# A change to a kernel

A Trainium2 kernel in Tile. Each change is traced through the code before it is run; then its result is given, and at the end why.

## The inputs

From the reference program:

~~~python
D_MODEL = 1024
BATCH = 1
SEQ = 2048
DEPTH = 1
CHUNK = 64
D_MIX = D_MODEL
D_ATT = D_MIX // 2
N_ATT_HEADS = 8
ATT_HEAD_DIM = D_ATT // N_ATT_HEADS
LEFT_CHUNKS = 8
BAND = (LEFT_CHUNKS + 1) * CHUNK
REL_CLIP = 128
D_GLA_V = D_MIX - D_ATT
N_GLA_HEADS = 4
D_GLA_K = D_GLA_V // 2
GLA_HEAD_K = D_GLA_K // N_GLA_HEADS
GLA_HEAD_V = D_GLA_V // N_GLA_HEADS
GLA_LOW_RANK = 16
GLA_TAU = 16.0
D_PLE = 256
LN_EPS = 1e-5
RMS_EPS = 1e-6
DEEPNORM_ALPHA = (2.0 * DEPTH) ** 0.25
DEEPNORM_BETA = (8.0 * DEPTH) ** -0.25
D_IN_PROJ = 4 * D_ATT + 2 * D_GLA_K + 2 * D_GLA_V + GLA_LOW_RANK
kernel_name = "hymba_chunked_attn_gla_deepnorm"
_first_inputs = setup_inputs
_narrow_inputs = setup_inputs
~~~

The reference program's inputs, by name, type and shape:

~~~text
x: float32 [1, 2048, 1024]
p: float32 [1, 1, 2048, 256]
ln_in_g: float32 [1024]
ln_in_b: float32 [1024]
w_in: float32 [1, 1024, 3600]
w_gla_gate: float32 [1, 16, 256]
b_gla_gate: float32 [1, 256]
rel_bias: float32 [1, 8, 257]
gla_norm_g: float32 [1, 4, 128]
w_out: float32 [1, 1024, 1024]
w_ple: float32 [1, 256, 1024]
w_ple_gate: float32 [1, 1024, 1024]
b_ple_gate: float32 [1, 1024]
ln_g: float32 [1, 1024]
ln_b: float32 [1, 1024]
~~~

## The kernel

This version passes the check below. Parts that the changes do not touch are left out, as marked.

~~~python
import heapq
from contextlib import ExitStack
import numpy as np
import concourse.bacc as bacc
import concourse.bass as bass
import concourse.tile as tile
from concourse import mybir
from concourse._compat import with_exitstack
from concourse.bass_utils import run_bass_kernel_spmd
import concourse._compat as _compat
def _quiet(msg, *args, **kwargs):
    kwargs.pop("level", None)
_compat.warn_once_per_call_stack = _quiet
_compat.log.warn_once_per_call_stack = _quiet
try:
    bass.log.warn_once_per_call_stack = _quiet
except Exception:
    pass
F32 = mybir.dt.float32
F32R = mybir.dt.float32r
I32 = mybir.dt.int32
AF = mybir.ActivationFunctionType
OP = mybir.AluOpType
AX = mybir.AxisListType
NEG = -1e30
ALPHA = 2.0 ** 0.25
NU = 61
DELAY = 1
LN_EPS = 1e-5
RMS_EPS = 1e-6
TAU_INV = 1.0 / 16.0
QSCALE = 0.125
# ... lines 33 to 48 left out
):
    nc = tc.nc
    seq = x.shape[0]
    NSB = seq // 1024
    base = ctx.enter_context(tc.tile_pool(name="base", bufs=1))
    pool_w = ctx.enter_context(tc.tile_pool(name="pool_w", bufs=8))
    pool_r = ctx.enter_context(tc.tile_pool(name="pool_r", bufs=2))
    pool_u = ctx.enter_context(tc.tile_pool(name="pool_u", bufs=NU))
    pool_p = ctx.enter_context(tc.tile_pool(name="pool_p", bufs=5))
    pool_t = ctx.enter_context(tc.tile_pool(name="pool_t", bufs=4))
    small = ctx.enter_context(tc.tile_pool(name="small", bufs=4))
    dram = ctx.enter_context(tc.tile_pool(name="dram", bufs=1, space=bass.MemoryType.DRAM))
    pproj = ctx.enter_context(tc.tile_pool(name="pproj", bufs=2, space=bass.MemoryType.PSUM))
    ptp = ctx.enter_context(tc.tile_pool(name="ptp", bufs=1, space=bass.MemoryType.PSUM))
    def U(name, dt=F32):
        return pool_u.tile([128, 512], dt, name=name, tag="u")
# ... lines 65 to 68 left out
    def defer(n, fn, heap=pend):
        clock["n"] += 1
        heapq.heappush(heap, (clock["t"] + n, clock["n"], fn))
    def run_pend(limit, heap=pend):
        while heap and heap[0][0] <= limit:
            heapq.heappop(heap)[2]()
    def step(sd):
        try:
            w = next(sd["gen"])
            sd["due"] += (1 if w is None else w) * sd["scale"]
            sd["done"] += 1
            if sd["done"] == sd["limit"]:
                sd["over"] = True
        except StopIteration:
            sd["over"] = True
    def tick():
        clock["t"] += 1
        run_pend(clock["t"])
        run_pend(clock["t"], lazy)
        for sd in list(sides):
            while not sd["over"] and sd["due"] <= clock["t"]:
                step(sd)
    def set_side(gen, scale=1.0, delay=0.0, limit=None, carry=False):
        sides.append({"gen": gen, "scale": scale, "due": clock["t"] + 1 + delay, "done": 0,
                      "limit": limit, "over": False, "carry": carry})
    def end_sides(every=False):
        for sd in list(sides):
            while not sd["over"] and (every or not sd["carry"]):
                step(sd)
        sides[:] = [sd for sd in sides if not sd["over"]]
    def end_pend():
        run_pend(1 << 60)
# ... lines 101 to 103 left out
    ident = base.tile([128, 128], F32, name="ident")
    anti = base.tile([128, 128], F32, name="anti")
# ... lines 106 to 110 left out
    vecs = base.tile([128, 30], F32, name="vecs")
# ... lines 112 to 114 left out
    hbpg = base.tile([128, 8], F32, name="hbpg")
    nc.vector.tensor_scalar(hbpg, vecs[:, 16:24], 0.5, None, op0=OP.mult)
    nhalf = base.tile([128, 8], F32, name="nhalf")
    nc.vector.memset(nhalf, -0.5)
    state = [[base.tile([128, 128], F32, name=f"st{s}_{i}") for i in range(2)] for s in range(2)]
    for s in range(2):
        nc.vector.memset(state[s][0], 0.0)
    wgt = base.tile([128, 256], F32R, name="wgt")
    def copy_split(src, hi, lo, lo_eng):
        nc.vector.tensor_copy(hi, src)
        lo_eng.tensor_tensor(lo, src, hi.bitcast(F32), op=OP.subtract)
    def rstd_of(var, eps, n):
        v1 = small.tile([128, 4], F32, name="v1")
        nc.vector.tensor_scalar(v1[:, :n], var, eps, None, op0=OP.add)
        r = small.tile([128, 4], F32, name="rstd")
        nc.gpsimd.tensor_tensor(r[:, :n], v1[:, :n], nhalf[:, :n], op=OP.pow)
        return r
    def x_load(sb, g, blocks=range(4)):
        xs = []
        for b in blocks:
            t0 = sb * 1024 + g * 512 + b * 128
            xs.append([U("x"), U("x")])
            for hf in range(2):
                nc.sync.dma_start(xs[-1][hf], x[t0:t0 + 128, hf * 512:(hf + 1) * 512])
        return xs
    def pair_stat(sts):
        mv = small.tile([128, 2, 2], F32, name="bmv2")
        for b, st in enumerate(sts):
            nc.vector.bn_aggr(mv[:, b, :], st)
        return mv, rstd_of(mv[:, :, 1], LN_EPS, 2)
    def pair_nm(mv, r):
        nm = small.tile([128, 2], F32, name="nmr2")
        nc.vector.scalar_tensor_tensor(nm, mv[:, :, 0], -1.0, r[:, 0:2], op0=OP.mult, op1=OP.mult)
        return nm
    def x_stat(xs, blocks):
        sts = []
        for b in blocks:
            st = small.tile([128, 2, 6], F32, name="bst")
            for i, h in enumerate(xs[b]):
                nc.vector.bn_stats(st[:, i, :], h)
            sts.append(st)
            yield
        mr = pair_stat(sts)
        yield
        nm = pair_nm(*mr)
        yield mr[1], nm
    def x_half(t, r, nm, b, eng):
        if eng is nc.scalar:
            nc.scalar.activation(t, t, AF.Identity, bias=nm[:, b:b + 1], scale=r[:, b:b + 1])
        else:
            eng.tensor_scalar(t, t, r[:, b:b + 1], nm[:, b:b + 1], op0=OP.mult, op1=OP.add)
    def x_norm(xs, on_act=False):
        for b in range(4):
            st = small.tile([128, 2, 6], F32, name="bst")
            for i, h in enumerate(xs[b]):
                nc.vector.bn_stats(st[:, i, :], h)
            mv = small.tile([128, 2], F32, name="bmv")
# ... lines 172 to 174 left out
            if on_act:
                nm = small.tile([128, 1], F32, name="nmr")
# ... lines 177 to 183 left out
    def ln_T(g, xs, pst, blocks=range(4)):
        c0 = blocks[0] * 128
        c = slice(c0, c0 + 128 * len(blocks))
        for k in range(8):
            ps = pst()
            for b in blocks:
                nc.tensor.transpose(ps[:, b * 128:(b + 1) * 128],
                                    xs[b][k // 4][:, (k % 4) * 128:(k % 4 + 1) * 128], ident)
            t = U("t")
# ... lines 193 to 196 left out
            copy_split(t[:, c], hT_hi[k][g][:, c], hT_lo[k][g][:, c],
                       nc.vector if k % 2 or len(blocks) < 4 else nc.gpsimd)
            yield
    order = []
    wt = {}
    def w_tile(pool, dt, i, name, tag="w"):
        n = order[i].shape[1] * order[i].shape[2]
        return pool.tile([128, 1088], dt, name=name, tag=tag)[:, 0:n].rearrange(
            "p (k c) -> p k c", c=order[i].shape[2])
    def w_load(i, pool=pool_r, tag="r"):
        if i >= len(order) or i in wt:
            return
        wt[i] = w_tile(pool, F32, i, "wraw", tag)
        nc.sync.dma_start(wt[i], order[i])
    def w_split(i, part=None):
        if i not in wt or isinstance(wt[i], tuple) and len(wt[i]) == 2:
            return
        if part != "lo":
            raw = wt[i]
            hi = w_tile(pool_w, F32R, i, "whi")
            if part == "act":
                nc.scalar.activation(hi, raw, AF.Copy)
            else:
                nc.vector.tensor_copy(hi, raw)
            wt[i] = (raw, hi, None)
        if part in (None, "lo"):
            raw, hi, _ = wt[i]
            lo = w_tile(pool_w, F32R, i, "wlo")
            nc.gpsimd.tensor_tensor(lo, raw, hi.bitcast(F32), op=OP.subtract)
            wt[i] = (hi, lo)
    def w_next(i):
        w_split(i)
        w_load(i + 2)
    def w_done(i):
        del wt[i]
        defer(DELAY, lambda: w_next(i + 4), lazy)
    def gemm(i, ks, c0, rhs, evac, last, cols=slice(0, 512), ps=None, lo_last=False):
        w_split(i)
        hi, lo = wt[i]
        if ps is None:
            ps = pproj.tile([128, 512], F32, name="proj")
# ... lines 238 to 242 left out
        for k, l, m in sum(job, []):
            nc.tensor.matmul(ps[:, cols], lhsT=l[:, c0 + k, :], rhs=rhs(k)[m][:, cols],
                             start=(j == 0), stop=(j == n - 1))
            j += 1
# ... lines 247 to 250 left out
        if evac:
            defer(1, lambda: evac(ps))
    def h_rhs(g):
        return lambda k: (hT_hi[k][g], hT_lo[k][g])
    AQ, AK, AV, AG, GQ, GK, GV, GG = 0, 4, 8, 12, 16, 18, 20, 24
    for sb in range(NSB):
# ... lines 257 to 266 left out
    def take(n):
        c = cur[0]
        cur[0] += n
        return list(range(c, c + n))
    def load_rows():
        rows = []
        for i in range(2):
            for hf in range(2):
                t = pool_p.tile([128, 640], F32, name="rows", tag="p")
                nc.sync.dma_start(t[:, 0:512], bass.AP(
                    tensor=lnrow.tensor, offset=lnrow.offset + i * 1024 + hf * 512,
                    ap=[[0, 128], [1, 512]]))
                rows.append(t[:, 0:512])
        return rows
    def ln_store(sb, g, b, hf, y, rows, eng, mul=None):
        (mul or nc.vector).tensor_tensor(y, y, rows[hf], op=OP.mult)
        eng.tensor_tensor(y, y, rows[2 + hf], op=OP.add)
        ln_put(sb, g, b, hf, y)
    def ln_put(sb, g, b, hf, y):
        t0 = sb * 1024 + g * 512 + b * 128
        nc.sync.dma_start(out[t0:t0 + 128, hf * 512:(hf + 1) * 512], y)
    def ln_out(sb, g, rows, ys, pst):
        for b in range(4):
            st = small.tile([128, 2, 6], F32, name="bst")
            pss = []
            for hf in range(2):
                ps = pst()
                for k in range(4):
                    nc.tensor.transpose(ps[:, k * 128:(k + 1) * 128],
                                        ys[hf * 4 + k][:, b * 128:(b + 1) * 128], ident)
                nc.vector.bn_stats(st[:, hf, :], ps)
                pss.append(ps)
                yield
            mv = small.tile([128, 2], F32, name="bmv")
            nc.vector.bn_aggr(mv, st)
            nm = small.tile([128, 1], F32, name="nmu")
# ... lines 303 to 309 left out
            for hf in range(2):
                nc.vector.scalar_tensor_tensor(y[hf], y[hf], r[:, 0:1], rows[hf],
                                               op0=OP.mult, op1=OP.mult)
                nc.gpsimd.tensor_tensor(y[hf], y[hf], rows[2 + hf], op=OP.add)
                ln_put(sb, g, b, hf, y[hf])
            yield
    def ln_last(sb, g, rows, ys, pst):
        st = [small.tile([128, 8, 6], F32, name="bst8") for _ in range(4)]
        y = [[U("ysb"), U("ysb")] for _ in range(4)]
        pss = {}
        def part(b, ks, ps):
            c = lambda k: slice(k % 4 * 128, k % 4 * 128 + 128)
            for k in ks:
                nc.tensor.transpose(ps[:, c(k)], ys[k][:, b * 128:(b + 1) * 128], ident)
            for k in ks:
                nc.vector.bn_stats(st[b][:, k, :], ps[:, c(k)])
        sc = {}
        def scale(b0):
            mv, r = pair_stat(st[b0:b0 + 2])
            nm = pair_nm(mv, r)
            for b in range(2):
                sc[b0 + b] = mv[:, b, 0:1], r[:, b:b + 1], nm[:, b:b + 1]
        def fin(b, hf, eng, mul=None):
            src = pss[b] if hf else y[b][0]
            nc.scalar.activation(y[b][hf], src, AF.Identity, bias=sc[b][2], scale=sc[b][1])
            ln_store(sb, g, b, hf, y[b][hf], rows, eng, mul)
        def fin_v(b, hf):
            src = pss[b] if hf else y[b][0]
            t = y[b][hf]
            nc.vector.scalar_tensor_tensor(t, src, sc[b][0], rows[hf], op0=OP.subtract, op1=OP.mult)
            nc.vector.scalar_tensor_tensor(t, t, sc[b][1], rows[2 + hf], op0=OP.mult, op1=OP.add)
            ln_put(sb, g, b, hf, t)
        for b in range(4):
            ps = pst(0)
            part(b, range(4), ps)
            nc.scalar.activation(y[b][0], ps, AF.Copy)
            yield 3
        yield 2
# ... lines 348 to 356 left out
        yield 3
        fin(0, 1, nc.gpsimd)
        fin(0, 0, nc.gpsimd)
        yield 1
        for b in range(2, 4):
            pss[b] = pst(b - 2)
            part(b, range(4, 6), pss[b])
        fin(1, 0, nc.gpsimd, nc.gpsimd)
        yield 3.5
        fin(1, 1, nc.gpsimd)
        yield 2
        for b in range(2, 4):
# ... lines 369 to 373 left out
        for b in range(2, 4):
            fin_v(b, 1)
            fin(b, 0, nc.gpsimd)
    def silu_evac(ps, k, g, first):
        t = U("t")
        nc.scalar.activation(t, ps, AF.Tanh, scale=0.5)
        if first:
            mix[k][g] = U("mix")
            nc.vector.scalar_tensor_tensor(mix[k][g], t, 1.0, ps, op0=OP.add, op1=OP.mult)
        else:
            nc.vector.scalar_tensor_tensor(t, t, 1.0, ps, op0=OP.add, op1=OP.mult)
            nc.vector.scalar_tensor_tensor(mix[k][g], t, 0.5, mix[k][g], op0=OP.mult, op1=OP.mult)
    Fd = dram.tile([8, 128, 768], F32, name="relrows")
    khist = dram.tile([4, 2, 128, 512], F32, name="khist")
    vhist = dram.tile([4, 2, 128, 512], F32, name="vhist")
    def rel_load():
        ext = pool_t.tile([128, 6, 256], F32, name="ext", tag="t").rearrange("p a b -> p (a b)")[0:8, 0:768]
        nc.sync.dma_start(ext[:, 511:767], relr[:, 0:256])
        return ext
    def rel_rows(ext):
        nc.vector.memset(ext[:, 767:768], 0.0)
        nc.vector.tensor_copy(ext[:, 0:511], ext[:, 511:512].to_broadcast([8, 511]))
        nc.scalar.dma_start(Fd, ext[:, None, :].to_broadcast([8, 128, 768]))
    def gla_phase(sb):
        es = ExitStack()
        gps = es.enter_context(tc.tile_pool(name="glaps", bufs=1, space=bass.MemoryType.PSUM))
        glrT = [U("glrT", F32R), U("glrT", F32R)]
        for t in glrT:
            nc.gpsimd.memset(t.bitcast(F32), 0.0)
        antib = anti.bitcast(I32)[:, None, :].to_broadcast([128, 2, 128])
        att = []
        ps_tp = lambda: ptp.tile([128, 512], F32, name="tp")
        ps_kv = lambda: gps.tile([128, 512], F32, name="kvp")
        ins = {}
        def ev_q(u):
            def ev(ps):
                ins[u, "q"] = U("gq")
                nc.scalar.activation(ins[u, "q"], ps, AF.Copy, scale=QSCALE)
            return ev
        def ev_k(u):
            def ev(ps):
                ins[u, "k"] = U("gk")
                nc.scalar.activation(ins[u, "k"], ps, AF.Copy)
            return ev
        def gemm_v(i, u, b0, lo_last=False, last=False):
# ... lines 419 to 422 left out
            W = [wt[i + n] if nw > 256 else [t.rearrange("p (k a) c -> p k (a c)", a=2) for t in wt[i + n]]
# ... lines 424 to 429 left out
            for b in (b0, b0 + 1):
                if nw > 256 or b == b0:
                    ps = pproj.tile([128, 512], F32, name="proj")
                c0 = 0 if nw > 256 else b % 2 * 256
                job = [[(k, hT_hi, 0), (k, hT_lo, 0), (k, hT_hi, 1)] for k in range(8)]
                if lo_last:
                    job = [x[:2] for x in job] + [x[2:] for x in job]
                job = sum(job, [])
                for n, (k, h, m) in enumerate(job):
                    nc.tensor.matmul(ps[:, c0:c0 + nw], lhsT=h[k][g][:, b * 128:(b + 1) * 128],
                                     rhs=W[k // 4][m][:, k % 4, :], start=(n == 0), stop=(n == 23))
                    j += 1
                    if j % 8 == 0:
                        tick()
                if nw > 256:
                    defer(1, lambda ps=ps, b=b: ev_vg(ps, u, b))
            if last:
                w_done(i)
                w_done(i + 1)
            if nw == 256:
                v = ins[u, "v"][b0 // 2].rearrange("p b c -> p (b c)")
                defer(1, lambda: nc.scalar.activation(v, ps, AF.Copy))
        def ev_vg(ps, u, b):
            v, gl = ins[u, "v"][b // 2][:, b % 2, :], ins[u, "g"]
            nc.scalar.activation(v, ps[:, 0:256], AF.Copy)
            nc.scalar.activation(gl[:, b * 16:b * 16 + 16], ps[:, 256:272], AF.Copy)
            if b == 3:
                defer(3, lambda: ev_g(u % 2, gl))
        def ev_g(g, gl):
            p2 = ps_kv()
            for b in range(4):
                nc.tensor.transpose(p2[0:16, b * 128:(b + 1) * 128], gl[:, b * 16:b * 16 + 16], ident)
            hl = glrT[g]
            nc.scalar.activation(hl[0:16, :], p2[0:16, :], AF.Copy)
            nc.scalar.activation(hl[64:80, :], p2[0:16, :], AF.Copy)
            nc.vector.tensor_tensor(hl[32:48, :], p2[0:16, :], hl[0:16, :].bitcast(F32), op=OP.subtract)
        def state_split(s, i):
            for h in range(2):
                r, c = slice(64 * h, 64 * h + 64), slice(128 * h, 128 * h + 128)
                copy_split(state[s][i][r, :], sd[i][0][r, c], sd[i][1][r, c], nc.vector)
        def unit(s, g):
            u = 2 * s + g
            q, k = ins.pop((u, "q")), ins.pop((u, "k"))
            v = ins.pop((u, "v"))
            eL, en, L, qf, qn, kf, kd, qp = (U(n) for n in ("eL", "en", "L", "qf", "qn", "kf", "kd", "qp"))
            c8 = lambda t: t.rearrange("p (c t) -> p c t", t=64)
            c42 = lambda t: t.rearrange("p (b c t) -> p b c t", c=2, t=64)
            z = ps_kv()
            nc.tensor.matmul(z, lhsT=wgt[:, s * 128:(s + 1) * 128], rhs=glrT[g], start=True, stop=True)
            bg = bgate[:, s:s + 1]
            yield 1
            nc.scalar.activation(eL, z, AF.Abs, bias=bg)
            nc.scalar.activation(eL, eL, AF.Exp, scale=-1.0)
            vh = [U("gvh", F32R).rearrange("p (b c) -> p b c", c=256) for _ in range(2)]
            vl = [U("gvl", F32R).rearrange("p (b c) -> p b c", c=256) for _ in range(2)]
            for i in range(2):
                copy_split(v[i], vh[i], vl[i], nc.gpsimd)
            nc.vector.tensor_scalar(en, z, bg, 0.0, op0=OP.add, op1=OP.min)
            yield 2
            nc.scalar.activation(eL, eL, AF.Ln, bias=1.0)
            yield 2.2
            nc.vector.tensor_tensor(en, en, eL, op=OP.subtract)
            nc.vector.tensor_tensor_scan(L, mask, en, 0.0, OP.mult, OP.add)
            yield 1.5
            nc.scalar.activation(eL, L, AF.Exp, scale=TAU_INV)
            nc.scalar.activation(en, L, AF.Exp, scale=-TAU_INV)
            Le = c42(L)[:, :, :, 63]
            W = small.tile([128, 4, 2], F32, name="W")
            nc.vector.tensor_tensor(W[:, :, 0], Le[:, :, 0], Le[:, :, 1], op=OP.add)
            nc.vector.tensor_copy(W[:, :, 1], Le[:, :, 1])
            dA = small.tile([128, 4, 2], F32, name="dA")
            yield 1.2
            kn = pool_t.tile([128, 6, 256], F32, name="kn", tag="t").rearrange(
                "p a b -> p (a b)")[:, 0:768].rearrange("p (b a t) -> p b a t", b=4, a=3)
            nc.gpsimd.tensor_tensor(c42(kd), W[:, :, :, None].to_broadcast([128, 4, 2, 64]), c42(L),
                                    op=OP.subtract)
            nc.vector.tensor_tensor(kn[:, :, 1, :], Le[:, :, 0:1].to_broadcast([128, 4, 64]),
                                    c42(L)[:, :, 0, :], op=OP.subtract)
            nc.scalar.activation(dA[:, :, 0], W[:, :, 0], AF.Exp, scale=TAU_INV)
            nc.scalar.activation(dA[:, :, 1], Le[:, :, 0], AF.Exp, scale=TAU_INV)
            nc.vector.tensor_tensor(qf, q, eL, op=OP.mult)
            yield 1.5
            nc.scalar.activation(kn[:, :, 1, :], kn[:, :, 1, :], AF.Exp, scale=TAU_INV)
            nc.scalar.activation(kd, kd, AF.Exp, scale=TAU_INV)
            nc.vector.tensor_tensor(kn[:, :, 0:3:2, :], c42(k), c42(en), op=OP.mult)
            nc.gpsimd.tensor_tensor(qn, q, en, op=OP.mult)
            yield 1.5
            nc.vector.tensor_tensor(kn[:, :, 1, :], kn[:, :, 1, :], c42(k)[:, :, 0, :], op=OP.mult)
            nc.vector.tensor_tensor(kd, kd, k, op=OP.mult)
            nc.gpsimd.tensor_tensor(kf, k, eL, op=OP.mult)
            yield 1.5
            nc.vector.tensor_copy(c42(qp)[:, :, 0, :], c42(qf)[:, :, 0, :])
            nc.vector.tensor_tensor(c42(qp)[:, :, 1, :], c42(qf)[:, :, 1, :],
                                    dA[:, :, 1:2].to_broadcast([128, 4, 64]), op=OP.mult)
            qs = U("qsh", F32R), U("qsl", F32R)
            copy_split(qp, *qs, nc.gpsimd)
            if g == 0:
                state_split(s, 0)
            p2 = ps_kv()
            for b in range(4):
                nc.tensor.transpose(p2[:, b * 128:(b + 1) * 128], kd[:, b * 128:(b + 1) * 128], ident)
            kdT = U("kdTh", F32R), U("kdTl", F32R)
            nc.scalar.activation(kdT[0], p2, AF.Copy)
            nc.vector.tensor_tensor(kdT[1], p2, kdT[0].bitcast(F32), op=OP.subtract)
            yield 2
            def scores(bp):
                CN = [gps.tile([128, 4, 128], F32, name=f"CN{h}") for h in range(2)]
                for bb in range(2):
                    b = 2 * bp + bb
                    for a in range(2):
                        for h in range(2):
                            r = slice(64 * h, 64 * h + 64)
                            t0 = b * 128 + a * 64
                            nc.tensor.matmul(CN[h][:, bb, a * 64:a * 64 + 64],
                                             lhsT=kn[r, b, a:a + 2, :].rearrange("p a t -> p (a t)"),
                                             rhs=qf[r, t0:t0 + 64], start=True, stop=True)
                    for h in range(2):
                        r = slice(64 * h, 64 * h + 64)
                        nc.tensor.matmul(CN[h][:, 2 + bb, :], lhsT=kf[r, b * 128:(b + 1) * 128],
                                         rhs=qn[r, b * 128:(b + 1) * 128], start=True, stop=True)
                for h in range(2):
                    A = att[bp][:, h]
                    nc.scalar.activation(A[0:64], CN[h][0:64, 0:2], AF.Copy)
                    nc.scalar.activation(A[64:128, :, 64:128], CN[h][64:128, 0:2, 64:128], AF.Copy)
                    nc.vector.copy_predicated(A, antib, CN[h][:, 2:4])
            def mid(bp):
                for bb in range(2):
                    b = 2 * bp + bb
                    so, sn = state[s][b % 2], state[s][(b + 1) % 2]
                    kvp = ps_kv()[:, 0:256]
                    for m, (i, w) in enumerate(((0, vh), (0, vl), (1, vh))):
                        nc.tensor.matmul(kvp, lhsT=kdT[i][:, b * 128:(b + 1) * 128], rhs=w[bp][:, bb, :],
                                         start=(m == 0), stop=(m == 2))
                    sh, sl = sd[b % 2]
                    for m, (i, w) in enumerate(((0, sh), (0, sl), (1, sh))):
                        nc.tensor.matmul(O[bp][:, 2 * bb:2 * bb + 2, :].rearrange("p h d -> p (h d)"),
                                         lhsT=qs[i][:, b * 128:(b + 1) * 128], rhs=w, start=(m == 0), stop=False)
                    for h in range(2):
                        nc.tensor.matmul(O[bp][:, 2 * bb + h, :], lhsT=att[bp][:, h, bb, :],
                                         rhs=v[bp][:, bb, h * 128:(h + 1) * 128], start=False, stop=(h == 1))
                    for h in range(2):
                        r = slice(64 * h, 64 * h + 64)
                        nc.vector.scalar_tensor_tensor(sn[r, :], so[r, :], dA[r, b, 0:1],
                                                       kvp[r, h * 128:(h + 1) * 128], op0=OP.mult, op1=OP.add)
                    if g == 0 or b < 3:
                        state_split(s, (b + 1) % 2)
                    yield
            scores(0)
            yield 1.5
            scores(1)
            yield 1.5
            O = [gps.tile([128, 4, 128], F32, name=f"O{h}") for h in range(2)]
            for bp in range(2):
                yield from mid(bp)
            set_side(tail(s, g, O), carry=True)
        def tail(s, g, O):
            sq = [U(f"sq{h}").rearrange("p (b d) -> p b d", b=4) for h in range(2)]
            for h in range(2):
                nc.scalar.activation(sq[h], O[h], AF.Square)
            yield 2
            rs = []
            for h in range(2):
                ss = small.tile([128, 4], F32, name="ss")
                nc.vector.tensor_reduce(ss, sq[h], axis=AX.X, op=OP.add)
                nc.vector.tensor_scalar(ss, ss, 1.0 / 128.0, None, op0=OP.mult)
                rs.append(rstd_of(ss, RMS_EPS, 4))
            yield 3
            for h in range(2):
# ... lines 598 to 600 left out
            for h in range(2):
                p2 = gps.tile([128, 4, 128], F32, name=f"O{h}").rearrange("p a b -> p (a b)")
                for b in range(4):
                    nc.tensor.transpose(p2[:, b * 128:(b + 1) * 128], sq[b // 2][:, b % 2 * 2 + h, :], ident)
                mix[4 + 2 * s + h][g] = U("mix")
                nc.scalar.activation(mix[4 + 2 * s + h][g], p2, AF.Copy,
                                     scale=gnorm[:, 2 * s + h:2 * s + h + 1])
                yield 2
# ... lines 609 to 611 left out
        def four(idx, s, g):
            u = 2 * s + g
            for b0 in (0, 2):
                gemm_v(idx[0], u, b0, last=(g == 1 and b0 == 2))
            gemm(idx[2], 8, 0, h_rhs(g), ev_q(u), g == 1)
            gemm(idx[3], 8, 0, h_rhs(g), ev_k(u), g == 1)
        def head(idx):
            names = ("O0", "O1", "tp")
            n = [0]
            def bank():
                n[0] += 1
                m = names[n[0] % 3]
                return ps_tp() if m == "tp" else gps.tile([128, 4, 128], F32, name=m).rearrange(
                    "p a b -> p (a b)")
            pss = [gps.tile([128, 4, 128], F32, name=f"CN{i}").rearrange("p a b -> p (a b)")
                    for i in range(2)]
            lo, hi = slice(0, 256), slice(256, 512)
            E = mybir.EngineType
            xs = edge["x0"]
            def side():
# ... lines 632 to 641 left out
                for r in (0, 32, 64):
                    r = slice(r, r + 16)
                    nc.vector.tensor_copy(wgt[r, :], wgr[r, :])
                nc.vector.tensor_tensor(wgt[r, :], wgr[r, :], wgt[r, :].bitcast(F32), op=OP.subtract)
# ... lines 646 to 648 left out
            with tc.manual_schedule(engines={E.DVE, E.Activation, E.Pool}):
# ... lines 650 to 654 left out
                w_split(0, "lo")
                for hf, b, eng in ((0, 0, nc.scalar), (0, 1, nc.vector), (1, 0, nc.vector), (1, 1, nc.scalar)):
                    x_half(xs[b][hf], *v, b, eng)
                w_split(1, "act")
                w_split(1, "lo")
                for _ in ln_T(0, xs, bank, range(0, 2)):
                    pass
                w_split(2, "act")
                w_split(2, "lo")
                for v in x_stat(xs, (2, 3)):
                    pass
                w_split(3, "act")
                for hf, b, eng in ((0, 0, nc.scalar), (0, 1, nc.vector), (1, 0, nc.vector), (1, 1, nc.scalar)):
                    x_half(xs[2 + b][hf], *v, b, eng)
                w_split(3, "lo")
                w_load(4)
                w_load(5)
                set_side(side(), delay=8, scale=0.9)
                gemm_v(idx[0], 0, 0, True)
                for m in (2, 3):
                    gemm(idx[m], 8, 0, h_rhs(0), None, False, lo, pss[m - 2], True)
                gemm_v(idx[0], 0, 2)
                for m in (2, 3):
                    gemm(idx[m], 8, 0, h_rhs(0), (ev_q, ev_k)[m - 2](0), False, hi, pss[m - 2])
                end_sides()
                end_pend()
        turn = [0]
        def ps_any():
            turn[0] += 1
            return gps.tile([128, 4, 128], F32, name=("CN0", "CN1", "O0", "O1")[turn[0] % 4]).rearrange(
                "p a b -> p (a b)")
        yield ps_any
        if sb:
            four(a, 0, 0)
        else:
            head(a)
        mask = U("smask")
        nc.gpsimd.memset(mask, 1.0)
        nc.gpsimd.memset(mask.rearrange("p (c t) -> p c t", t=64)[:, :, 0:1], 0.0)
        sd = []
        for i in range(2):
            t = U("sd", F32R)
            nc.gpsimd.memset(t.bitcast(F32), 0.0)
            sd.append((t[:, 0:256], t[:, 256:512]))
            t = U(f"att{i}")
            nc.gpsimd.memset(t, 0.0)
            att.append(t.rearrange("p (h b t) -> p h b t", h=2, b=2))
        end_sides()
        end_pend()
        set_side(unit(0, 0))
        four(a, 0, 1)
        end_sides()
        end_pend()
        set_side(unit(0, 1))
        four(b4, 1, 0)
        end_sides()
        end_pend()
        set_side(unit(1, 0))
        four(b4, 1, 1)
        end_sides()
        end_pend()
        set_side(unit(1, 1))
        for n in range(2):
            for g in range(2):
                gemm(gg[n], 8, 0, h_rhs(g),
                     lambda ps, n=n, g=g: silu_evac(ps, 4 + n, g, False), g == 1)
        end_sides()
        end_pend()
        def close():
            end_sides(True)
            es.close()
        edge["close"] = close
    def attn_phase(sb):
        es = ExitStack()
        aps = None
        Q = {}
        K = {}
        V = {}
        def ev_q(pr, g):
            def ev(ps):
                qh = [U("qh", F32R), U("qh", F32R)]
                ql = [U("ql", F32R), U("ql", F32R)]
                for h in range(2):
                    r = slice(64 * h, 64 * h + 64)
                    for d in (h, 1 - h):
                        o = slice(64 * d, 64 * d + 64)
                        nc.scalar.activation(qh[h][o, :], ps[r, :], AF.Copy, scale=QSCALE)
                    for d in (h, 1 - h):
                        o = slice(64 * d, 64 * d + 64)
                        nc.vector.scalar_tensor_tensor(ql[h][o, :], ps[r, :], QSCALE,
                                                       qh[h][r, :].bitcast(F32),
# ... lines 746 to 748 left out
        def ev_k(pr, g):
            def ev(ps):
                for h in range(2):
                    K[pr, g, h] = t = U("k", F32R)
                    r = slice(64 * h, 64 * h + 64)
                    o = slice(64 - 64 * h, 128 - 64 * h)
                    nc.scalar.activation(t[r, :], ps[r, :], AF.Copy)
                    nc.vector.tensor_tensor(t[o, :], ps[r, :], t[r, :].bitcast(F32), op=OP.subtract)
                    if g == 1 and sb + 1 < NSB:
                        nc.sync.dma_start(khist[pr, h], t.bitcast(F32))
            return ev
        def ev_v(pr, g):
            def ev(ps):
                t = U("t")
                nc.scalar.activation(t, ps, AF.Copy)
                def tr():
                    p2 = ptp.tile([128, 512], F32, name="tp")
                    for b in range(4):
                        nc.tensor.transpose(p2[:, b * 128:(b + 1) * 128],
                                            t[:, b * 128:(b + 1) * 128], ident)
                    p4 = p2.rearrange("p (b h d) -> p b h d", b=4, h=2)
                    for h in range(2):
                        V[pr, g, h] = t2 = U("v", F32R)
                        v3 = t2.rearrange("p (b d) -> p b d", b=4)
                        nc.scalar.activation(v3[:, :, 0:64], p4[:, :, h, :], AF.Copy)
                        nc.vector.tensor_tensor(v3[:, :, 64:128], p4[:, :, h, :],
                                                v3[:, :, 0:64].bitcast(F32), op=OP.subtract)
# ... lines 776 to 779 left out
        def hist(pr, h):
            if sb == 0:
                return
            for d, name, src in ((K, "k", khist), (V, "v", vhist)):
                d[pr, -1, h] = t = U(name, F32R)
                nc.sync.dma_start(t.bitcast(F32), src[pr, h])
        bias = {}
        def load_bias(pr, h):
            f = Fd[:]
            bias[pr, h] = t = pool_p.tile([128, 640], F32, name="bias", tag="p")
            nc.gpsimd.memset(t[64:128, 0:64], NEG)
            nc.gpsimd.memset(t[0:64, 576:640], NEG)
            for r0 in (0, 64):
                nc.sync.dma_start(t[r0:r0 + 64, r0:r0 + 576], bass.AP(
                    tensor=f.tensor, offset=f.offset + (2 * pr + h) * 128 * 768 + 127 + r0 * 768,
                    ap=[[767, 64], [1, 576]]))
        steps = [(pr, g, h, qp, a) for pr in range(4) for g in range(2) for h in range(2)
                 for qp in range(2) for a in range(2)]
        st = {}
        pts = {}
        pvs = {}
        att = {}
        def blk(n):
            pr, g, h, qp, a = steps[n]
            i = sb * 8 + g * 4 + 2 * qp + a
            return i, min(i, 4) + 1
        def S(n):
            pr, g, h, qp, a = steps[n]
            qh, ql = Q[pr, g]
            i, nkb = blk(n)
            j = 2 * qp + a
            ncol = nkb * 128
            ps = aps.tile([128, 1024], F32, name="S")
            lq = qh[h][:, j * 128:(j + 1) * 128]
            r = slice(64 * h, 64 * h + 64)
            ll = ql[h][:, j * 128:(j + 1) * 128]
            n_cur = min(nkb, j + 1) * 128
# ... lines 817 to 820 left out
            for d0, gi, c0, n1 in parts:
                kt = K[pr, gi, h]
                nc.tensor.matmul(ps[:, d0:d0 + n1], lhsT=lq, rhs=kt[:, c0:c0 + n1],
                                 start=True, stop=False)
                nc.tensor.matmul(ps[:, d0:d0 + n1], lhsT=ll, rhs=kt[:, c0:c0 + n1],
                                 start=False, stop=True)
            P = pool_p.tile([128, 640], F32, name="P", tag="p")
            s4 = small.tile([128, 4], F32, name="s4")
# ... lines 829 to 835 left out
        def norm(n):
            ncol = blk(n)[1] * 128
            P, s4 = st[n]
            nc.vector.reciprocal(s4[:, 3:4], s4[:, 2:3])
            nc.gpsimd.tensor_scalar(P[:, :ncol], P[:, :ncol], s4[:, 3:4], 1.0,
                                    op0=OP.mult, op1=OP.mult)
        def T(n):
            a = steps[n][4]
            i, nkb = blk(n)
            P, _ = st.pop(n)
            if a == 0:
                pts[n // 2] = (pool_t.tile([128, 6, 256], F32R, name="PTh", tag="t"),
                               pool_t.tile([128, 6, 256], F32R, name="PTl", tag="t"))
            Th, Tl = pts[n // 2]
            k0 = max(0, i - a - 4)
            d = i - nkb + 1 - k0
            cs = slice(a * 128, (a + 1) * 128)
            for b0 in range(0, nkb, 3):
                nb = min(3, nkb - b0)
                ps = aps.tile([128, 3, 128], F32, name="PT", bufs=2)
                for b in range(nb):
                    nc.tensor.transpose(ps[:, b, :], P[:, (b0 + b) * 128:(b0 + b + 1) * 128], ident)
                ks = slice(d + b0, d + b0 + nb)
                nc.scalar.activation(Th[:, ks, cs], ps[:, :nb, :], AF.Copy)
                nc.vector.tensor_tensor(Tl[:, ks, cs], ps[:, :nb, :], Th[:, ks, cs].bitcast(F32),
                                        op=OP.subtract)
        def PV(n):
            pr, g, h, qp, _ = steps[n]
            i, _ = blk(n - 1)
            Th, Tl = pts.pop(n // 2)
            if qp == 0:
                pvs[pr, g, h] = aps.tile([128, 512], F32, name="PV")
# ... lines 868 to 871 left out
            for m, (T_, b) in enumerate(jobs):
                c0 = 128 if b == i + 1 else 0
                c1 = 128 if b == i - 4 else 256
                gi, kb = b // 4 - 2 * sb, b % 4
                nc.tensor.matmul(pv[:, qp * 256 + c0:qp * 256 + c1],
                                 lhsT=V[pr, gi, h][:, kb * 128:(kb + 1) * 128],
                                 rhs=T_[:, b - k0, c0:c1], start=(m == 0),
                                 stop=(m == len(jobs) - 1))
            if qp == 1:
                fold(pr, g, h)
        def fold(pr, g, h):
            pv = pvs.pop((pr, g, h))
            if h == 0:
                att[pr, g] = U("pvt")
            t = att[pr, g]
            r, o = slice(64 * h, 64 * h + 64), slice(64 - 64 * h, 128 - 64 * h)
            nc.scalar.activation(t[r, :], pv[o, :], AF.Copy)
            nc.vector.tensor_tensor(t[r, :], pv[r, :], t[r, :], op=OP.add)
            if h == 1:
                nc.vector.scalar_tensor_tensor(mix[pr][g], t, 0.5, mix[pr][g],
                                               op0=OP.mult, op1=OP.mult)
                del att[pr, g]
        def attn():
            N = len(steps)
            for n in range(N + 4):
                if 0 <= n - 1 < N:
                    norm(n - 1)
                if n < N:
                    pr, g, h, qp, a = steps[n]
                    if g == 1 and qp == 1 and a == 1 and pr < 3:
                        S(n)
                        load_bias(pr + 1, h)
# ... lines 904 to 913 left out
        for pr in range(4):
            idx = take(4)
            for g in range(2):
# ... lines 917 to 925 left out
                gemm(idx[3], 8, 0, h_rhs(g),
                     lambda ps, pr=pr, g=g: silu_evac(ps, pr, g, True), g == 1)
                end_sides()
                end_pend()
                if aps is None:
                    edge.pop("close")()
                    aps = es.enter_context(tc.tile_pool(name="attnps", bufs=1, space=bass.MemoryType.PSUM))
        gg = take(2)
        set_side(run, scale=0.7, delay=1)
        for g in range(2):
            for n in range(2):
                gemm(gg[n], 8, 0, h_rhs(g),
                     lambda ps, n=n, g=g: silu_evac(ps, 6 + n, g, False), g == 1)
                if n == 1 and g == 0:
                    set_side(mix_split(0), delay=2)
# ... lines 941 to 945 left out
    def mix_split(g):
        for k in (4, 5, 0, 1, 2, 3, 6, 7):
            mh[k][g] = U("mh", F32R)
            if g == 1 and k < 4:
                ml[k][g] = pool_p.tile([128, 640], F32R, name="mlp", tag="p")[:, 0:512]
            else:
                ml[k][g] = U("ml", F32R)
            copy_split(mix[k][g], mh[k][g], ml[k][g], nc.gpsimd if k % 2 else nc.vector)
            yield
    edge = {}
    def out_phase(sb):
        es = ExitStack()
        ops = es.enter_context(tc.tile_pool(name="outps", bufs=1, space=bass.MemoryType.PSUM))
        ps_tq = lambda: ops.tile([128, 512], F32, name="tq", bufs=3)
# ... lines 960 to 962 left out
        def p_T(g):
            big = lambda name, dt: pool_t.tile([128, 6, 256], dt, name=name, tag="t")
            pr_ = big("praw", F32)[:, 0:4, :]
            t0 = sb * 1024 + g * 512
            nc.sync.dma_start(pr_, p[t0:t0 + 512, :].rearrange("(b t) d -> t b d", t=128))
            yield
            yield
            flat = lambda t: t.rearrange("p a b -> p (a b)")[:, 0:1024]
            h_, l_ = flat(big("pTh", F32R)), flat(big("pTl", F32R))
            for k in range(2):
                ps = ps_tq()
                for b in range(4):
                    nc.tensor.transpose(ps[:, b * 128:(b + 1) * 128],
                                        pr_[:, b, k * 128:(k + 1) * 128], ident)
                c = slice(k * 512, (k + 1) * 512)
                nc.scalar.activation(h_[:, c], ps, AF.Copy)
                nc.vector.tensor_tensor(l_[:, c], ps, h_[:, c].bitcast(F32), op=OP.subtract)
                pT[k] = (h_[:, c], l_[:, c])
                yield
        def ev_r(s, g):
            def ev(ps):
                t = U("t")
                nc.vector.scalar_tensor_tensor(t, hT_hi[s][g].bitcast(F32), ALPHA, ps,
                                               op0=OP.mult, op1=OP.add)
                nc.vector.scalar_tensor_tensor(t, hT_lo[s][g].bitcast(F32), ALPHA, t,
                                               op0=OP.mult, op1=OP.add)
                nc.scalar.activation(hT_hi[s][g], t, AF.Copy)
                nc.vector.tensor_tensor(hT_lo[s][g], t, hT_hi[s][g].bitcast(F32), op=OP.subtract)
            return ev
        def ev_ple(s):
            def ev(ps):
                ple[s] = U("ple")
                nc.scalar.activation(ple[s], ps, AF.Copy)
            return ev
        def r_sum(s, g):
            y = ys[g][s] = U("y")
            nc.gpsimd.tensor_tensor(y, hT_hi[s][g].bitcast(F32), hT_lo[s][g].bitcast(F32), op=OP.add)
        def ev_y(s, g, cols=slice(0, 512)):
            def ev(ps):
                t = U("t")[:, cols]
                nc.scalar.activation(t, ps[:, cols], AF.Tanh, scale=0.5, bias=hbpg[:, s:s + 1])
                nc.vector.scalar_tensor_tensor(t, t, 1.0, ple[s][:, cols], op0=OP.add, op1=OP.mult)
                if ys[g][s] is not None:
                    y = ys[g][s][:, cols]
                    nc.vector.scalar_tensor_tensor(y, t, 0.5, y, op0=OP.mult, op1=OP.add)
                    return
                y = ys[g][s] = U("y")
                nc.vector.scalar_tensor_tensor(y, t, 0.5, hT_hi[s][g].bitcast(F32),
                                               op0=OP.mult, op1=OP.add)
                nc.vector.tensor_tensor(y, y, hT_lo[s][g].bitcast(F32), op=OP.add)
# ... lines 1013 to 1017 left out
        for s in range(0, 8, 2):
            for g in range(2):
                if s == 6 and g == 1 and nxt:
                    xs = x_load(sb + 1, 0)
                for n in range(2):
                    gemm(wos[s + n], 8, 0, lambda k, g=g: (mh[k][g], ml[k][g]),
                         ev_r(s + n, g), g == 1)
        end_sides()
        end_pend()
        for g in range(2):
            pw = take(2)
            for s in range(8):
                gemm(pw[s // 4], 2, 2 * (s % 4), lambda k: pT[k], ev_ple(s), s % 4 == 3)
            end_pend()
            if g == 0:
                def side():
                    yield from p_T(1)
                    if nxt:
                        yield from x_norm(xs, True)
                set_side(side(), scale=3)
            else:
                rows = load_rows()
                def side():
                    if nxt:
                        yield from ln_T(0, xs, ps_tq)
                        edge["x"] = x_load(sb + 1, 1)
                    yield from ln_out(sb, 0, rows, ys[0], ps_tq)
                    if nxt:
                        yield from x_norm(edge["x"], True)
                set_side(side(), scale=1.0 if nxt else 1.1)
                if not nxt:
                    bank = lambda n: ptp.tile([128, 512], F32, name="tp") if n else ps_tq()
                    set_side(ln_last(sb, 1, rows, ys[1], bank), delay=32, carry=True)
            idx = take(8)
            whole = 8 if nxt or g == 0 else 4
# ... lines 1053 to 1081 left out
            def side(ps_tp=ps_any):
                yield from ln_T(1, edge["x"], ps_tp)
                yield from ln_out(*edge["out"], ps_tp)
# ... lines 1085 to 1089 left out
_INS = ["x", "p", "wi", "wv", "wo", "wpg", "wple", "vec", "lnrow", "relr", "wgate"]
# ... lines 1091 to 1093 left out
    def slabs(w):
        k, n = w.shape
        return c(w.reshape(k // 128, 128, n // 128, 128).transpose(2, 1, 0, 3))
# ... lines 1097 to 1116 left out
def build(ins, body):
    nc = bacc.Bacc("TRN2", target_bir_lowering=False, num_devices=1)
    args = [nc.dram_tensor(f"in_{n}_dram", ins[n].shape, mybir.dt.from_np(ins[n].dtype),
                           kind="ExternalInput").ap() for n in _INS]
    seq = ins["x"].shape[0]
    o = nc.dram_tensor("out_0_dram", (seq, 1024), F32, kind="ExternalOutput").ap()
    with tile.TileContext(nc) as tc:
        body(tc, *args, o)
    nc.finalize()
    return nc
def kernel(**inputs):
    ins = _layout(inputs)
    nc = build(ins, hymba_layer_kernel)
    r = run_bass_kernel_spmd(nc, [{f"in_{n}_dram": ins[n] for n in _INS}], core_ids=[0])
    return r.results[0]["out_0_dram"].reshape(1, -1, 1024)
~~~

## The check

Each version is built for the chip and then run in the instruction-level simulator with its race detector on. The run must end, and the outputs must be finite and agree with the reference within bounds. A version can fail by a data race, a semaphore race, a deadlock, NaN or inf, wrong values, a read of memory that it has not written, or a refusal by the build. The simulator fills memory that was never written with NaN and refuses most reads of bytes that still belong to an earlier tile. Tile gives a tile its slot at its first write; tiles of one tag take their slots in the order in which the code first writes them, while other ready work may be reordered; a deadlock over slots is found when the kernel is built. The race detector takes semaphore waits and drains, with what follows from them, as order. Queue order serves between TensorE's matmuls and transposes, except in the row-tile case below; on another engine it does not order a compute instruction's write after an earlier compute instruction's read, whatever the distance. It also counts as data races, when nothing orders them, two engines on one PSUM bank and 32-partition quadrant, reads included; two matmuls from different row tiles of one tiling mode into one bank and quadrant; and two Pool instructions in which different Q7 cores both read or both write the same 16 partitions, the cores being counted from each operand's start partition. A wait on an engine's compute instruction covers its earlier compute instructions. Most reads of SBUF or PSUM bytes last written under another tensor's name are refused, padding included.

## Change 1, to the kernel above

~~~diff
--- before.py
+++ after.py
@@ -507,7 +507,12 @@
                                     c42(L)[:, :, 0, :], op=OP.subtract)
             nc.scalar.activation(dA[:, :, 0], W[:, :, 0], AF.Exp, scale=TAU_INV)
             nc.scalar.activation(dA[:, :, 1], Le[:, :, 0], AF.Exp, scale=TAU_INV)
-            nc.vector.tensor_tensor(qf, q, eL, op=OP.mult)
+            for i in range(2):
+                for h in range(2):
+                    r, c = slice(64 * h, 64 * h + 64), slice(256 * i, 256 * i + 256)
+                    nc.vector.tensor_tensor(qd[i][r, :, h, :], q[r, c].rearrange("p (b t) -> p b t", b=2),
+                                            eL[r, c].rearrange("p (b t) -> p b t", b=2), op=OP.mult)
+            nc.gpsimd.tensor_tensor(qf, q, eL, op=OP.mult)
             yield 1.5
             nc.scalar.activation(kn[:, :, 1, :], kn[:, :, 1, :], AF.Exp, scale=TAU_INV)
             nc.scalar.activation(kd, kd, AF.Exp, scale=TAU_INV)
@@ -533,25 +538,24 @@
             nc.vector.tensor_tensor(kdT[1], p2, kdT[0].bitcast(F32), op=OP.subtract)
             yield 2
             def scores(bp):
-                CN = [gps.tile([128, 4, 128], F32, name=f"CN{h}") for h in range(2)]
+                C, N = [gps.tile([128, 2, 2, 128], F32, name=f"CN{i}") for i in range(2)]
                 for bb in range(2):
                     b = 2 * bp + bb
                     for a in range(2):
-                        for h in range(2):
-                            r = slice(64 * h, 64 * h + 64)
-                            t0 = b * 128 + a * 64
-                            nc.tensor.matmul(CN[h][:, bb, a * 64:a * 64 + 64],
-                                             lhsT=kn[r, b, a:a + 2, :].rearrange("p a t -> p (a t)"),
-                                             rhs=qf[r, t0:t0 + 64], start=True, stop=True)
+                        nc.tensor.matmul(C[:, bb, a, :],
+                                         lhsT=kn[:, b, a:a + 2, :].rearrange("p a t -> p (a t)"),
+                                         rhs=qd[bp][:, bb, :, a * 64:a * 64 + 64], start=True, stop=True)
                     for h in range(2):
                         r = slice(64 * h, 64 * h + 64)
-                        nc.tensor.matmul(CN[h][:, 2 + bb, :], lhsT=kf[r, b * 128:(b + 1) * 128],
+                        nc.tensor.matmul(N[:, bb, h, :], lhsT=kf[r, b * 128:(b + 1) * 128],
                                          rhs=qn[r, b * 128:(b + 1) * 128], start=True, stop=True)
+                C = C.rearrange("p b a (h t) -> p b a h t", h=2)
                 for h in range(2):
                     A = att[bp][:, h]
-                    nc.scalar.activation(A[0:64], CN[h][0:64, 0:2], AF.Copy)
-                    nc.scalar.activation(A[64:128, :, 64:128], CN[h][64:128, 0:2, 64:128], AF.Copy)
-                    nc.vector.copy_predicated(A, antib, CN[h][:, 2:4])
+                    A4 = A.rearrange("p b (a t) -> p b a t", a=2)
+                    nc.scalar.activation(A4[0:64], C[0:64, :, :, h, :], AF.Copy)
+                    nc.scalar.activation(A4[64:128, :, 1, :], C[64:128, :, 1, h, :], AF.Copy)
+                    nc.vector.copy_predicated(A, antib, N[:, :, h, :])
             def mid(bp):
                 for bb in range(2):
                     b = 2 * bp + bb
@@ -692,7 +696,11 @@
         nc.gpsimd.memset(mask, 1.0)
         nc.gpsimd.memset(mask.rearrange("p (c t) -> p c t", t=64)[:, :, 0:1], 0.0)
         sd = []
+        qd = []
         for i in range(2):
+            t = U("qd")
+            nc.gpsimd.memset(t, 0.0)
+            qd.append(t.rearrange("p (b h t) -> p b h t", b=2, h=2))
             t = U("sd", F32R)
             nc.gpsimd.memset(t.bitcast(F32), 0.0)
             sd.append((t[:, 0:256], t[:, 256:512]))
~~~

### Trace

1. Hunks in order.
- Hunk 1 (`unit`): four VectorE multiplies write `qd[i][r, :, h, :]` from `q` and `eL`. The `qf` multiply moves from VectorE to GpSimd. SBUF only, tag "u".
- Hunk 2a (`scores`): the PSUM tiles become `C` (name `CN0`) and `N` (name `CN1`), shape [128, 2, 2, 128] fp32, pool `gps`, bufs=1. They are now split by kind and no longer by head.
- Hunk 2b: the `kn` matmul loses its `h` loop, takes all 128 partitions, reads `qd[bp]` and writes `C[:, bb, a, :]`.
- Hunk 2c: the `kf`/`qn` matmul keeps its `h` loop and 64-partition slices, and its output moves from `CN[h][:, 2 + bb, :]` to `N[:, bb, h, :]`.
- Hunk 2d: the evacuation reads `C` on ScalarE and `N` on VectorE through new views.
- Hunk 3 (`gla_phase`): two new `U("qd")` tiles, zeroed by GpSimd memsets, viewed [p, b=2, h=2, t=128].

2. Who writes `qd` before its first read? `nc.gpsimd.memset(t, 0.0)` covers all 512 columns on 128 partitions of each tile, under the name "qd", before `set_side(unit(0, 0))`. Hunk 1 then writes:
- i=0, h=0: partitions 0-63, columns 0-127 and 256-383, from `q` columns 0-255.
- i=0, h=1: partitions 64-127, columns 128-255 and 384-511.
- i=1, h=1 (last trip): the same positions of `qd[1]`, from `q` columns 256-511.

The off-diagonal blocks are never rewritten and stay zero for all four units. No unwritten byte is read.

3. Are hunk 1's operands legal? `q[r, c]` and `eL[r, c]` both start at partition 64h, so the two SBUF inputs share a quadrant, and the output starts there too. All three have shape [64, 2, 128]. `eL` holds `exp(L/16)` by then, from `nc.scalar.activation(eL, L, AF.Exp, scale=TAU_INV)`, the same value the old `qf` line read. The next unit's writes to `qd` follow the previous unit's matmul reads on the same tile, a write-after-read that Tile tracks and guards with a semaphore. VectorE neighbours are the `kn[:, :, 1, :]` subtract before and the `kn[:, :, 0:3:2, :]` multiply after, neither touching `qd`.

4. The GpSimd `qf` multiply: `qf`, `q`, `eL` are SBUF tiles, all starting at partition 0 with 128 partitions, so no PSUM operand and each Q7 core handles its own 16 partitions. Its Pool neighbours are the `kd` subtract and `nc.gpsimd.tensor_tensor(qn, q, en, ...)`, which also reads `q` from partition 0: same core on same partitions. `qf` is still needed by the two `qp` lines, which read it on VectorE as a tracked cross-engine dependency. This closes.

5. Slots. Tag "u" has NU = 61 slots, and two more are now held from the memsets to the `scores` calls of `unit(1, 1)`, `qd[0]` to `scores(0)` and `qd[1]` to `scores(1)`. No new SBUF bytes are reserved. Could the tag run out and deadlock at build? Printed holders during a unit include 32 for `hT_hi`/`hT_lo` if all are `U` tiles, 2 `glrT`, 1 mask, 2 `sd`, 2 `att`, 2 `qd`, 8 temporaries, 4 `vh`/`vl`, 2 `qs`, 2 `kdT`, 2 `sq` of a `tail`, the inputs of two units, and `mix` tiles that accumulate. Not all are live together: `L`, `eL`, `en`, `q`, `k` end before `kdT` is written. The allocations in `gemm_v` and `ln_T` are partly left out, so the peak cannot be formed. The question stays open as a possibility only.

6. PSUM space. 2 × 2 × 128 × 4 B = 2048 B per partition, one bank each, equal to the [128, 4, 128] tiles that `head` and `ps_any` allocate under the same names. The bank count is unchanged.

7. Values of `C`. For bp=0, bb=0, a=0: `lhsT=kn[:, 0, 0:2, :]` is [128, 128], `rhs=qd[0][:, 0, :, 0:64]` is [128, 2, 64], output columns 0-127 in order (h, t). For head h the moving columns are zero on the other head's partitions, so the 128-row contraction equals the old 64-row one, provided `kn` is finite. `kn` is written on all 128 partitions in slots 0, 1 and 2 by the three printed writers. Last trip, bp=1, bb=1, a=1: `kn[:, 3, 1:3, :]`, `qd[1][:, 1, :, 64:128]`, columns 384-511. Each has `start=True, stop=True` on disjoint columns, nothing accumulates, and clearing written-bits leaves data. All four use the whole array, so queue order serves.

8. Evacuation indices. `A4[0:64]` is [64, b, a, t] and takes `C[0:64, :, :, h, :]`, matching the old `CN[h][0:64, 0:2]` whose column was a·64+t. `A4[64:128, :, 1, :]` matches the old `64:128` column slice. `N[:, :, h, :]` is [128, 2, 128], matching `A` and `antib`. ScalarE now reads only bank `CN0` and VectorE only bank `CN1`, so the readers cannot meet on a bank. The layout is consistent.

9. The `N` matmuls. Before, h=0 wrote bank `CN0` and h=1 wrote bank `CN1`, so each row tile had its own tile. Now, for bp=0, bb=0:
- h=0: `lhsT=kf[0:64, 0:128]`, `rhs=qn[0:64, 0:128]`, output `N[:, 0, 0, :]`, bytes 0-511 of the bank, partitions 0-127.
- h=1: `lhsT=kf[64:128, 0:128]`, `rhs=qn[64:128, 0:128]`, output `N[:, 0, 1, :]`, bytes 512-1023 of the same bank, partitions 0-127.

For bb=1 the pair writes bytes 1024-1535 and 1536-2047. The Trainium skill's page "TensorE: Matmul & The Clock Gate" states that the row position of a tile follows the start partition of the operands, so these are row tiles 0 and 64 of one 64-row mode, and that matmuls in distinct row groups run concurrently. The 128 stationary columns make each output span all four quadrants.

10. Does anything order the pair? They are adjacent on the TensorE queue with no other instruction between them. Their columns are disjoint, so no data dependency exists. Both carry `start=True`, and a same-bank pair on TensorE gets queue order only from Tile. Any wait on the h=1 matmul would concern `kf` or `qn`, produced earlier by GpSimd, and says nothing about the h=0 matmul finishing. The Trainium skill's page "PSUM — Partial Sum Buffer" states that different row tiles cannot use one bank at the same time, that software must synchronise them, and that different addresses in one bank and quadrant still collide. The check counts two matmuls from different row tiles of one mode into one bank and quadrant as a data race. The removed indexing `CN[h]` was what kept them apart, and no printed line replaces it.

11. Ranking. The slot shortage of step 5 would appear at build, but it is only possible and rests on unseen lines. The bank conflict of steps 9-10 is present on every schedule, first at `scores(0)` of `unit(0, 0)`, bb=0, on bank `CN1`. Initialisation, legality and values close in steps 2-4 and 6-8. The forecast is a data race between the h=0 and h=1 matmuls into `N`.

Verdict before the run: it fails with a data race (chance of passing: 6 in 100).

### Result

The version failed with a data race.

~~~text
PsumBankConflict: PSUM bank conflict (core 0): PE WRITE(CN1_934) and the earlier PE WRITE(CN1_934) both use PSUM bank 4, partitions 0-31, and nothing orders them: the earlier instruction is PE instruction #384 and engine PE is only synchronized with PE instructions through #369. PSUM collision: two Tensor Engine matmuls from different row tiles (stationary operands at SBUF partitions 0 and 64, tiling mode 64x128) write the same PSUM bank quadrant (partitions 0-127 and 0-127) without ordering. The PE array runs different row tiles of one tiling mode concurrently; on trn2 this is NRT error 1004 (PSUM_COLLISION) at 4 or more fp32 columns per matmul and silently wrong sums at 1-2 columns.
Prior Instruction I-937 :  PE Matmult out=[dt.float32@CN1_934_set:[[512, 128], [1, 128]]] in=[dt.float32@qn_735_set:[[512, 64], [1, 128]], dt.float32@kf_736_set:[[512, 64], [1, 128]]] start_tensor_calc=True stop_tensor_calc=True tile_size=(64, 128) tile_position=(0, 0) 
Current Instruction I-938 :  PE Matmult out=[dt.float32@CN1_934_set+128:[[512, 128], [1, 128]]] in=[dt.float32@qn_735_set+32768:[[512, 64], [1, 128]], dt.float32@kf_736_set+32768:[[512, 64], [1, 128]]] start_tensor_calc=True stop_tensor_calc=True tile_size=(64, 128) tile_position=(64, 0) 
~~~

## Trying a fix

Steps 9 and 10 found this fault. I-937 and I-938 are the h=0 and h=1 `kf`/`qn` matmuls, tile positions (0, 0) and (64, 0), both into `CN1_934`, bank 4, with PE only synchronized through #369. A repair must give each head's matmul its own bank without adding a bank.

~~~diff
--- before.py
+++ after.py
@@ -539,22 +539,22 @@
             yield 2
             def scores(bp):
-                C, N = [gps.tile([128, 2, 2, 128], F32, name=f"CN{i}") for i in range(2)]
+                CN = [gps.tile([128, 2, 2, 128], F32, name=f"CN{i}") for i in range(2)]
                 for bb in range(2):
                     b = 2 * bp + bb
                     for a in range(2):
-                        nc.tensor.matmul(C[:, bb, a, :],
+                        nc.tensor.matmul(CN[bb][:, 0, a, :],
                                          lhsT=kn[:, b, a:a + 2, :].rearrange("p a t -> p (a t)"),
                                          rhs=qd[bp][:, bb, :, a * 64:a * 64 + 64], start=True, stop=True)
                     for h in range(2):
                         r = slice(64 * h, 64 * h + 64)
-                        nc.tensor.matmul(N[:, bb, h, :], lhsT=kf[r, b * 128:(b + 1) * 128],
+                        nc.tensor.matmul(CN[h][:, 1, bb, :], lhsT=kf[r, b * 128:(b + 1) * 128],
                                          rhs=qn[r, b * 128:(b + 1) * 128], start=True, stop=True)
-                C = C.rearrange("p b a (h t) -> p b a h t", h=2)
+                for bb in range(2):
+                    A4 = att[bp][:, :, bb, :].rearrange("p h (a t) -> p h a t", a=2)
+                    C = CN[bb][:, 0, :, :].rearrange("p a (h t) -> p h a t", h=2)
+                    nc.scalar.activation(A4[0:64], C[0:64], AF.Copy)
+                    nc.scalar.activation(A4[64:128, :, 1, :], C[64:128, :, 1, :], AF.Copy)
                 for h in range(2):
-                    A = att[bp][:, h]
-                    A4 = A.rearrange("p b (a t) -> p b a t", a=2)
-                    nc.scalar.activation(A4[0:64], C[0:64, :, :, h, :], AF.Copy)
-                    nc.scalar.activation(A4[64:128, :, 1, :], C[64:128, :, 1, h, :], AF.Copy)
-                    nc.vector.copy_predicated(A, antib, N[:, :, h, :])
+                    nc.vector.copy_predicated(att[bp][:, h], antib, CN[h][:, 1, :, :])
             def mid(bp):
                 for bb in range(2):
~~~

Row tile 0 now writes only `CN0` and row tile 64 only `CN1`; the merged `kn` matmuls use all 128 rows, another tiling mode, with one bank per `bb`. Each bank still holds 2048 bytes per partition, and no slot is added. ScalarE and VectorE again read the same banks, an order that Tile supplies, as in the original. Remaining risks are the permuted views, which keep shapes and at most three free dimensions, and a fault not reached before. Chance of passing: 89 in 100.

The patched version passed the check.

The run confirms that the build accepts the permuted views, that the outputs agree, and that no second fault shows (not run on a chip). The patch cures the fault. It gives up the split by kind: ScalarE and VectorE again read both banks. The cause's "must give each head's matmul its own bank" is too strong: a semaphore wait between the two would also serve, or one matmul over all 128 partitions, with one operand zeroed off its head's block as `qd` is, since the two heads would otherwise be summed.

## Why change 1 failed

The Trainium skill's page "PSUM — Partial Sum Buffer" gives the rule that decides the case: matmuls from different row tiles of one tiling mode must not write one bank and quadrant unordered. Before the change, `CN[h][:, 2 + bb, :]` protected these lines, with one tile and so one bank per row tile.

A chip would be harmed: that page reports error 1004 from 4 fp32 columns per matmul, and these have 128 (not run on a chip).

The trace in hindsight. Steps 9 and 10 decided it, and they hold.

Step 7 miscounts: "the three printed writers" of `kn` are four, namely the VectorE subtract, the ScalarE `Exp` and the VectorE multiply on slot 1, and the `0:3:2` multiply on slots 0 and 2. The coverage it claims holds.

Step 5 rested on left-out allocations; the first run settles it, since the version built without a slot deadlock. Steps 3 and 4 assumed Tile's dependency tracking, and the patched version, which keeps those lines, passed with the race detector on. That run also compared the values of step 7's products. The views of step 8 were replaced.

To carry over. When a change regroups PSUM outputs, check every matmul whose operands start at different SBUF partitions, such as 0 and 64: if two from different row tiles of one tiling mode now write one bank and quadrant, disjoint columns and queue order do not protect them; separate banks, a wait or an explicit drain between them, or one matmul over all 128 partitions as above would.
